# A change to a kernel

A Trainium2 kernel in Tile. Each change is traced through the code before it is run; then its result is given, and at the end why.

## The inputs

From the reference program:

~~~python
D_MODEL = 2048
BATCH = 1
SEQ = 256
DEPTH = 1
HEAD_DIM = 128
N_HEADS_A = 8
N_HEADS_B = 8
MIX_WIDTH = (N_HEADS_A + N_HEADS_B) * HEAD_DIM
KV_RANK = 256
IDX_HEADS = 16
IDX_DIM = 64
TOPK_MAX = 256
N_BUCKETS = 32
MAX_DISTANCE = 128
D_FF = 5632
CONV_WIDTH = 3
Q_BLOCK = 128
EPS = 1e-6
COL_SIZES = (
    N_HEADS_A * HEAD_DIM,
    KV_RANK,
    IDX_HEADS * IDX_DIM,
    IDX_DIM,
    IDX_HEADS,
    N_HEADS_B * HEAD_DIM,
    N_HEADS_B * HEAD_DIM,
    N_HEADS_B * HEAD_DIM,
    N_HEADS_B,
)
D_IN = sum(COL_SIZES)
kernel_name = 'hymba_dsa_fox_convffn_layer'
_drawn_inputs = setup_inputs
def setup_inputs(seed: int = 0) -> dict:
    key = jax.random.key(seed)
    ks = jax.random.split(key, 15)
    f32 = jnp.float32
    n = lambda k, s: jax.random.normal(k, s, f32)
    return {
        'x': n(ks[0], (BATCH, SEQ, D_MODEL)),
        'w_in': n(ks[1], (DEPTH, D_MODEL, D_IN)) * D_MODEL ** -0.5,
        'kv_norm_g': 1.0 + 0.02 * n(ks[2], (DEPTH, KV_RANK)),
        'w_uk': n(ks[3], (DEPTH, N_HEADS_A, HEAD_DIM, KV_RANK)) * KV_RANK ** -0.5,
        'w_uv': n(ks[4], (DEPTH, N_HEADS_A, KV_RANK, HEAD_DIM)) * KV_RANK ** -0.5,
        't5_table': 0.5 * n(ks[5], (N_BUCKETS, N_HEADS_A)),
        'fgate_b': 3.0 + 0.1 * n(ks[6], (DEPTH, N_HEADS_B)),
        'w_o': n(ks[7], (DEPTH, MIX_WIDTH, D_MODEL)) * MIX_WIDTH ** -0.5,
        'norm1_g': 1.0 + 0.02 * n(ks[8], (DEPTH, D_MODEL)),
        'norm2_g': 1.0 + 0.02 * n(ks[9], (DEPTH, D_MODEL)),
        'w_up': n(ks[10], (DEPTH, D_MODEL, 2 * D_FF)) * D_MODEL ** -0.5,
        'conv_w': 0.5 * n(ks[11], (DEPTH, CONV_WIDTH, 2 * D_FF)),
        'conv_b': 0.02 * n(ks[12], (DEPTH, 2 * D_FF)),
        'w_down': n(ks[13], (DEPTH, D_FF, D_MODEL)) * D_FF ** -0.5,
        'final_g': 1.0 + 0.02 * n(ks[14], (D_MODEL,)),
    }
def setup_inputs(seed=0):
    import zlib
    import numpy as np
    out = dict(_drawn_inputs(seed))
    spreads = {}
    factors = {'kv_norm_g': 8.0, 'fgate_b': 35.696, 'norm2_g': 4.828, 'conv_b': 4.455, 'final_g': 7.749}
    for name, (base, spread) in spreads.items():
        noise = np.random.default_rng([zlib.crc32(name.encode()), seed]).standard_normal(out[name].shape)
        drawn = base * np.exp(spread * noise) if base else spread * noise
        out[name] = __import__('jax').numpy.asarray(drawn.astype(out[name].dtype))
    for name, factor in factors.items():
        out[name] = (out[name] * factor).astype(out[name].dtype)
    return out
~~~

## The kernel

This version passes the check below.

~~~python
import math
from contextlib import ExitStack
import numpy as np
import concourse.bass as bass
import concourse.tile as tile
from concourse import mybir
from concourse._compat import with_exitstack
from concourse.masks import make_identity
F32 = mybir.dt.float32
F32R = mybir.dt.float32r
AF = mybir.ActivationFunctionType
ALU = mybir.AluOpType
T = 256
DM = 2048
KT = DM // 128
FF = 5632
FT = FF // 128
EPS = 1e-6
BIG = 1e30
HEADS = 8
NB, MAXD = 32, 128
G1, G2, GF, KVG, FB, CW, CB = 0, 16, 32, 48, 50, 51, 51 + 264
NVEC = CB + 88
NG = CW
WB = 4
MANUAL = ("PE",)
L_IX, L_TK = 14000, 5000
L_QK, L_SM, L_TP = 2600, 3200, 1900
@with_exitstack
def layer(ctx: ExitStack, tc: tile.TileContext, xT: bass.AP, vec: bass.AP, onehot: bass.AP,
          table: bass.AP, win: bass.AP, wkv: bass.AP, wo: bass.AP, wup: bass.AP, wdn: bass.AP,
          out: bass.AP):
    nc = tc.nc
    pe, act, dve, pool = nc.tensor, nc.scalar, nc.vector, nc.gpsimd
    PSUM = bass.MemoryType.PSUM
    const = ctx.enter_context(tc.tile_pool(name="const", bufs=1))
    wpool = ctx.enter_context(tc.tile_pool(name="weights", bufs=3))
    tmp = ctx.enter_context(tc.tile_pool(name="tmp", bufs=2))
    psa = ctx.enter_context(tc.tile_pool(name="psa", bufs=3, space=PSUM))
    psb = ctx.enter_context(tc.tile_pool(name="psb", bufs=5, space=PSUM))
    dram = ctx.enter_context(tc.tile_pool(name="dram", bufs=1, space=bass.MemoryType.DRAM))
    if MANUAL:
        ctx.enter_context(tc.manual_schedule(engines={getattr(mybir.EngineType, e) for e in MANUAL}))
    def f32(ap):
        return ap.bitcast(F32)
    vt = const.tile([128, NVEC], F32, name="vt")
    nc.scalar.dma_start(vt[:, :NG], vec[:, :NG])
    x_sb = const.tile([128, KT, T], F32, name="x_sb")
    xg = const.tile([128, KT, 2, T], F32R, name="xg")
    ident = const.tile([128, 128], F32, name="ident")
    ones = const.tile([128, 2], F32, name="ones")
    mhalf = const.tile([128, 2], F32, name="mhalf")
    def split(h, l, src, scale=None):
        if scale is None:
            act.activation(h, src, AF.Copy)
            dve.tensor_sub(l, src, f32(h))
        else:
            act.activation(h, src, AF.Copy, scale=scale)
            dve.scalar_tensor_tensor(l, src, scale, f32(h), op0=ALU.mult, op1=ALU.subtract)
    clock = [0.0]
    queue = []
    def step(job):
        try:
            job[0] = clock[0] + next(job[1])
        except StopIteration:
            queue.remove(job)
    def tick(ns):
        clock[0] += ns
        for job in list(queue):
            if job in queue and job[0] <= clock[0]:
                step(job)
    def later(gen, lag):
        job = [clock[0] + lag, gen]
        queue.append(job)
        return job
    def finish(*jobs):
        for job in jobs or list(queue):
            while job in queue:
                step(job)
    def halves(raw, n):
        for o in range(0, n, 1024):
            m = min(1024, n - o)
            wh = wpool.tile([128, 1024], F32R, name="wh", bufs=WB)
            wl = wpool.tile([128, 1024], F32R, name="wl", bufs=WB)
            split(wh[:, :m], wl[:, :m], raw[:, o:o + m])
            yield wh, wl
    def load(src, n):
        raw = wpool.tile([128, 2048], F32, name="raw")
        nc.sync.dma_start(raw[:, :n], src)
        return list(halves(raw, n))
    def mac(acc, wh, wl, r, first, last):
        pe.matmul(acc, wh, r, start=first, stop=False, skip_group_check=True)
        pe.matmul(acc[:, 0], wl, r[:, 0], start=False, stop=last, skip_group_check=True)
    def evict(acc):
        t = tmp.tile([128, T], F32, name="ev_t")
        act.activation(t, acc[:, 1], AF.Copy)
        return acc[:, 0], t
    def proj(srcs, rhs):
        acc = psa.tile([128, 2, T], F32, name="acc")
        n = sum(s.shape[-1] for s in srcs) // 128
        k = 0
        for s in srcs:
            for wh, wl in load(s, s.shape[-1]):
                for j in range(min(8, n - k)):
                    c = slice(j * 128, j * 128 + 128)
                    mac(acc, wh[:, c], wl[:, c], rhs(k), k == 0, k == n - 1)
                    k += 1
                    tick(325)
        return evict(acc)
    def xrhs(k):
        return xg[:, k]
    def scaled(ev, scale=None):
        a, t = ev
        u = tmp.tile([128, T], F32, name="ev_u", bufs=3)
        dve.tensor_add(u, a, t)
        if scale is not None:
            pool.tensor_mul(u, u, scale)
        return u
    def proj_in(i, scale=None):
        return scaled(proj([win[i]], xrhs), scale)
    def token_scale(sqsums, width):
        ps = psb.tile([128, 512], F32, name="att")
        for tt in range(2):
            for n, q in enumerate(sqsums):
                pe.matmul(ps[:, tt:tt + 1], q[:, tt * 128:tt * 128 + 128], ones[:, 0:1],
                          start=(n == 0), stop=(n == len(sqsums) - 1))
        v = tmp.tile([128, 2], F32, name="ts_v")
        dve.tensor_scalar(v, ps[:, 0:2], 1.0 / width, EPS, op0=ALU.mult, op1=ALU.add)
        r = tmp.tile([128, 2], F32, name="ts_r")
        e = tmp.tile([128, 2], F32, name="ts_e")
        pool.tensor_tensor(r, v, mhalf, op=ALU.pow)
        r2 = tmp.tile([128, 2], F32, name="ts_r2")
        dve.tensor_mul(e, r, r)
        dve.scalar_tensor_tensor(e, v, -0.5, e, op0=ALU.mult, op1=ALU.mult)
        dve.scalar_tensor_tensor(r2, e, 1.5, r, op0=ALU.add, op1=ALU.mult)
        return r2
    def along_free(r):
        ps = psb.tile([128, 512], F32, name="att")
        for tt in range(2):
            pe.matmul(ps[:, tt * 128:tt * 128 + 128], r[:, tt:tt + 1].to_broadcast([128, 128]), ident,
                      start=True, stop=True)
        return ps[:, :T]
    with ExitStack() as mctx:
        mixp = mctx.enter_context(tc.tile_pool(name="mixp", bufs=1))
        mix = mixp.tile([128, 16, 2, T], F32R, name="mix")
        with ExitStack() as actx:
            ap1 = actx.enter_context(tc.tile_pool(name="ap1", bufs=1))
            ap2 = actx.enter_context(tc.tile_pool(name="ap2", bufs=2))
            sq = ap1.tile([128, T], F32, name="sqsum")
            rs1 = ap1.tile([128, 2], F32, name="rs1")
            rb = ap1.tile([128, T], F32, name="rb")
            rbq = ap1.tile([128, T], F32, name="rbq")
            def squares(c):
                s4 = ap1.tile([128, 4, T], F32, name="s4", tag="e0")
                act.activation(s4, x_sb[:, 4 * c:4 * c + 4], AF.Square)
                p4 = sq if c == 0 else tmp.tile([128, T], F32, name="p4", bufs=1)
                dve.tensor_reduce(p4, s4.rearrange("p k t -> p t k"), axis=mybir.AxisListType.X, op=ALU.add)
                if c:
                    pool.tensor_add(sq, sq, p4)
            def norm1():
                yield 700
                dve.tensor_copy(rs1, token_scale([sq], DM))
                yield 1600
                ps = along_free(rs1)
                act.activation(rb, ps, AF.Copy)
                act.activation(rbq, ps, AF.Copy, scale=128.0 ** -0.5)
            accs = [psa.tile([128, 2, T], F32, name="acc") for _ in range(3)]
            accs.append(psb.tile([128, 2, T], F32, name="att"))
            evs = []
            for c in range(4):
                raw = wpool.tile([128, 2048], F32, name="raw")
                if c == 0:
                    for n in range(2):
                        nc.sync.dma_start(x_sb[:, 2 * n:2 * n + 2], xT[:, 2 * n:2 * n + 2])
                        nc.sync.dma_start(raw[:, n * 1024:n * 1024 + 1024], win[0][:, n * 1024:n * 1024 + 1024])
                    nc.sync.dma_start(vt[:, NG:], vec[:, NG:])
                    make_identity(nc, ident)
                    dve.memset(ones, 1.0)
                    dve.memset(mhalf, -0.5)
                else:
                    nc.sync.dma_start(x_sb[:, 4 * c:4 * c + 4], xT[:, 4 * c:4 * c + 4])
                    nc.sync.dma_start(raw, win[c])
                parts = []
                for n, p in enumerate(halves(raw, 2048)):
                    for k in (4 * c + 2 * n, 4 * c + 2 * n + 1):
                        split(xg[:, k, 0], xg[:, k, 1], x_sb[:, k], vt[:, G1 + k:G1 + k + 1])
                    parts.append(p)
                order = [(j, f) for j in range(4) for f in range(4)]
                if c == 3:
                    order = [(j, f) for f in range(4) for j in range(4)]
                    squares(3)
                    later(norm1(), 1300)
                for j, f in order:
                    wh, wl = parts[j // 2]
                    w = slice((j % 2 * 4 + f) * 128, (j % 2 * 4 + f) * 128 + 128)
                    mac(accs[f], wh[:, w], wl[:, w], xg[:, 4 * c + j], c + j == 0, c + j == 6)
                    tick(325)
                    if c == 3 and j == 3:
                        evs.append(evict(accs[f]))
                if c < 3:
                    squares(c)
            finish()
            identr = ap1.tile([128, 128], F32R, name="identr")
            act.activation(identr, ident, AF.Copy)
            tdd = dram.tile([HEADS, 128, 384], F32, name="tdd")
            def t5():
                oh = ap2.tile([NB, 384], F32, name="oh", tag="p")
                nc.scalar.dma_start(oh, onehot)
                tb = ap2.tile([NB, HEADS], F32, name="tb", tag="st")
                nc.scalar.dma_start(tb, table)
                yield 20000
                ps = psb.tile([128, 512], F32, name="att")
                pe.matmul(ps[:HEADS, :384], tb, oh, start=True, stop=True)
                td = ap2.tile([HEADS, 384], F32, name="td", tag="p")
                act.activation(td, ps[:HEADS, :384], AF.Copy)
                nc.scalar.dma_start(tdd[0:HEADS], td[:, None, :].to_broadcast([HEADS, 128, 384]))
            later(t5(), 0)
            s = scaled(evs[0], rb)
            kx = ap1.tile([128, 2, 2, T], F32R, name="kx")
            pool.memset(f32(kx), 0.0)
            split(kx[0:64, 0, 0], kx[0:64, 1, 0], s[0:64])
            nc.scalar.dma_start(f32(kx)[64:128, :, 1], f32(kx)[0:64, :, 0])
            sm = ap1.tile([128, T], F32, name="sm")
            dve.memset(sm, 0.0)
            dve.scalar_tensor_tensor(sm[64:80], s[64:80], 1.0 / 32.0, rb[64:80], op0=ALU.mult, op1=ALU.mult)
            tm = ap1.tile([128, 2, 128], F32, name="tm")
            nhl = ap1.tile([128, 2, T], F32R, name="nhl")
            def gates():
                G = slice(96, 104)
                gw = ap1.tile([128, 5, T], F32, name="gw", tag="e0")
                z, ab, y, y2, pl = (gw[G, n] for n in range(5))
                e = ab
                dve.tensor_scalar(z, s[G], vt[G, FB:FB + 1], None, op0=ALU.add)
                dve.tensor_scalar(y, z, -1.0, None, op0=ALU.mult)
                dve.tensor_tensor(ab, z, y, op=ALU.min)
                act.activation(e, ab, AF.Exp)
                dve.tensor_scalar(y2, e, 2.0, None, op0=ALU.add)
                dve.reciprocal(y, y2)
                dve.tensor_mul(y, y, e)
                dve.tensor_mul(y2, y, y)
                dve.tensor_scalar(pl, y2, 2.0 / 17, 2.0 / 15, op0=ALU.mult, op1=ALU.add)
                for n in (13, 11, 9, 7, 5, 3, 1):
                    dve.tensor_mul(pl, pl, y2)
                    dve.tensor_scalar(pl, pl, 2.0 / n, None, op0=ALU.add)
                dve.tensor_mul(pl, pl, y)
                dve.tensor_scalar(z, z, -1.0, 0.0, op0=ALU.mult, op1=ALU.max)
                dve.tensor_add(pl, pl, z)
                dve.memset(ab, 1.0)
                dve.tensor_tensor_scan(sm[G], ab, pl, 0.0, ALU.mult, ALU.add)
                split(nhl[:, 0], nhl[:, 1], sm)
                yield 12000
                ps = psb.tile([128, 512], F32, name="att")
                for tt in range(2):
                    pe.transpose(ps[:, tt * 128:tt * 128 + 128], sm[:, tt * 128:tt * 128 + 128], ident)
                act.activation(tm, ps[:, :256], AF.Copy)
            later(gates(), 0)
            av = ap1.tile([128, 4, T], F32, name="av", tag="e1")
            csq = [av[:, 2 + rt] for rt in range(2)]
            cT = ap1.tile([128, 2, 2, T], F32R, name="cT")
            for rt in range(2):
                dve.tensor_mul(av[:, rt], scaled(evs[1 + rt]), rb)
                act.activation(csq[rt], av[:, rt], AF.Square)
            def latent():
                r = token_scale(csq, 256)
                yield 1700
                rc = along_free(r)
                for rt in range(2):
                    dve.scalar_tensor_tensor(av[:, rt], av[:, rt], vt[:, KVG + rt:KVG + rt + 1], rc,
                                             op0=ALU.mult, op1=ALU.mult)
                    split(cT[:, rt, 0], cT[:, rt, 1], av[:, rt])
            later(latent(), 4000)
            sc = ap1.tile([128, 384], F32, name="sc")
            def causal(t, fill):
                v = t[:, 128:384].rearrange("p (b j) -> p b j", b=2)
                pool.affine_select(v, v, pattern=[[0, 2], [-1, 128]], compare_op=ALU.is_ge, fill=fill,
                                   base=0, channel_multiplier=1)
            def dots(i, qi):
                for tt in (1, 0):
                    nk = 128 + 128 * tt
                    d = psb.tile([128, 512], F32, name="att")
                    dv = d[:, :2 * nk].rearrange("p (a k) -> p a k", a=2)
                    ts = slice(tt * 128, tt * 128 + 128)
                    pe.matmul(dv, qi[:, 0, ts], kx[:, 0, :, :nk], start=True, stop=False)
                    pe.matmul(dv, qi[:, 0, ts], kx[:, 1, :, :nk], start=False, stop=False)
                    pe.matmul(dv, qi[:, 1, ts], kx[:, 0, :, :nk], start=False, stop=True)
                    rl = ap2.tile([128, 512], F32, name="rl", tag="kk", bufs=4)
                    act.activation(rl[:, :2 * nk], d[:, :2 * nk], AF.Relu)
                    o = sc[:, 0:256] if tt else sc[:, 256:384]
                    for a in range(2):
                        w = tm[:, tt, 64 + 2 * i + a:65 + 2 * i + a]
                        r = rl[:, a * nk:a * nk + nk]
                        if i == 0 and a == 0:
                            dve.tensor_scalar(o, r, w, None, op0=ALU.mult)
                        else:
                            dve.scalar_tensor_tensor(o, r, w, o, op0=ALU.mult, op1=ALU.add)
                yield 0
                if i == 7:
                    causal(sc, -3e38)
                    later(topk(), 1500)
            wk = ap1.tile([128, 384], F32, name="wk")
            m8 = ap1.tile([128, 16], F32, name="m8")
            mb = ap1.tile([128, 384], F32, name="mb")
            def topk():
                for r in range(8):
                    for tt in (1, 0):
                        c = slice(0, 256) if tt else slice(256, 384)
                        src = wk if r else sc
                        dve.max(m8[:, tt * 8:tt * 8 + 8], src[:, c])
                        dve.match_replace(wk[:, c], m8[:, tt * 8:tt * 8 + 8], src[:, c], -3e38)
                    yield L_TK
                dve.tensor_tensor(mb, wk, sc, op=ALU.is_equal)
                dve.tensor_scalar(mb, mb, -BIG, None, op0=ALU.mult)
            def query(i, u):
                qi = ap2.tile([128, 2, T], F32R, name="qk", bufs=4)
                split(qi[:, 0], qi[:, 1], u)
                return qi
            later(dots(0, query(0, scaled(evs[3]))), L_IX)
            for i in range(1, 8):
                later(dots(i, query(i, proj_in(3 + i))), max(2600, L_IX + (2000 - 5200) * i))
            pts = []
            for n in range(2):
                hl = ap1.tile([128, 2, 512], F32R, name=f"pt{n}", tag=f"e{n}")
                pool.memset(f32(hl)[:, :, :128], 0.0)
                pts.append((hl[:, 0], hl[:, 1]))
            count = [0]
            def head(q, k, comb, v, col, slot):
                lg = psb.tile([128, 512], F32, name="att")
                for tt in range(2):
                    ts = slice(tt * 128, tt * 128 + 128)
                    o = lg[:, tt * T:tt * T + T]
                    pe.matmul(o, q[:, 0, ts], k[:, 0], start=True, stop=False)
                    pe.matmul(o, q[:, 0, ts], k[:, 1], start=False, stop=False)
                    pe.matmul(o, q[:, 1, ts], k[:, 0], start=False, stop=True)
                p = ap2.tile([128, 384], F32, name="p")
                st = ap2.tile([128, 8], F32, name="st")
                for i, (o, n, w) in enumerate(((256, 256, 0), (0, 128, 256))):
                    pv = p[:, w:w + n]
                    dve.tensor_tensor_reduce(out=pv, in0=lg[:, o:o + n], in1=comb[:, w:w + n], op0=ALU.add,
                                             op1=ALU.min, scale=-1.0, scalar=3e38, accum_out=st[:, i:i + 1])
                    act.activation(pv, pv, AF.Exp, bias=st[:, i:i + 1], scale=-1.0,
                                   accum_out=st[:, 2 + i:3 + i])
                dve.reciprocal(st[:, 4:6], st[:, 2:4])
                dve.tensor_scalar(p[:, 0:256], p[:, 0:256], st[:, 4:5], None, op0=ALU.mult)
                dve.tensor_scalar(p[:, 256:384], p[:, 256:384], st[:, 5:6], None, op0=ALU.mult)
                yield L_SM
                tp = psb.tile([128, 512], F32, name="att")
                for dst, s_ in ((128, 128), (256, 256), (384, 0)):
                    pe.transpose(tp[:, dst:dst + 128], p[:, s_:s_ + 128], ident)
                ph, pl_ = pts[count[0] % 2]
                count[0] += 1
                split(ph[:, 128:], pl_[:, 128:], tp[:, 128:])
                yield L_TP
                o = psb.tile([128, 512], F32, name="att")
                n = 0
                for kt, w in ((0, 256), (1, 0)):
                    for a, b in ((0, ph), (0, pl_), (1, ph)):
                        pe.matmul(o[:, :T], v[:, a, kt, col:col + 128], b[:, w:w + 256],
                                  start=(n == 0), stop=(n == 5))
                        n += 1
                split(mix[:, slot, 0], mix[:, slot, 1], o[:, :T])
            kva = {}
            def keys_values(pr):
                (wh, wl), = load(wkv[pr], 1024)
                wh, wl = (w.rearrange("p (a m c) -> p a m c", a=2, m=2) for w in (wh, wl))
                yield 3000
                ks = []
                for hh in range(2):
                    c = slice(hh * 128, hh * 128 + 128)
                    o = psb.tile([128, 512], F32, name="att")
                    n = 0
                    for rt in range(2):
                        for w, b in ((wh, 0), (wh, 1), (wl, 0)):
                            pe.matmul(o[:, :T], w[:, 0, rt, c], cT[:, rt, b], start=(n == 0), stop=(n == 5))
                            n += 1
                    t = ap2.tile([128, 2, T], F32R, name="kk", tag="kk", bufs=4)
                    split(t[:, 0], t[:, 1], o[:, :T])
                    ks.append(t)
                    yield 1000
                o = psb.tile([128, 512], F32, name="att")
                for tt in range(2):
                    ts = slice(tt * 128, tt * 128 + 128)
                    n = 0
                    for rt in range(2):
                        for w, b in ((wh, 0), (wh, 1), (wl, 0)):
                            pe.matmul(o[:, tt * T:tt * T + T], cT[:, rt, b, ts], w[:, 1, rt, :],
                                      start=(n == 0), stop=(n == 5))
                            n += 1
                v = ap2.tile([128, 2, 2, 256], F32R, name="v")
                split(v[:, 0], v[:, 1], o.rearrange("p (a c) -> p a c", a=2))
                kva[pr] = (ks, v)
            nxt = 11
            for pr in range(4):
                accs = [psa.tile([128, 2, T], F32, name="acc") for _ in range(2)]
                for half in range(2):
                    for q_, (wh, wl) in enumerate(load(win[nxt + half], 2048)):
                        for j in range(4):
                            k = half * 8 + q_ * 4 + j
                            c = slice(j * 256, j * 256 + 256)
                            for tt in range(2):
                                ts = slice(tt * 128, tt * 128 + 128)
                                a = accs[tt][:, 0]
                                pe.matmul(a, xg[:, k, 0, ts], wh[:, c], start=(k == 0), stop=False)
                                pe.matmul(a, xg[:, k, 0, ts], wl[:, c], start=False, stop=False)
                                pe.matmul(a, xg[:, k, 1, ts], wh[:, c], start=False, stop=(k == KT - 1))
                            tick(650)
                nxt += 2
                v = ap2.tile([128, 2, 2, 256], F32R, name="v")
                for tt in range(2):
                    split(v[:, 0, tt], v[:, 1, tt], accs[tt][:, 0], rs1[:, tt:tt + 1])
                for hh in range(2):
                    h = 2 * pr + hh
                    nk = psb.tile([128, 512], F32, name="att")
                    sel = identr[:, 96 + h:97 + h].to_broadcast([128, 128])
                    pe.matmul(nk[:, :T], sel, nhl[:, 0], start=True, stop=False)
                    pe.matmul(nk[:, :T], sel, nhl[:, 1], start=False, stop=True)
                    cb = ap2.tile([128, 384], F32, name="comb")
                    for tt, w, n in ((1, 0, 256), (0, 256, 128)):
                        dve.tensor_scalar(cb[:, w:w + n], nk[:, :n], tm[:, tt, 96 + h:97 + h], None,
                                          op0=ALU.subtract)
                    causal(cb, -BIG)
                    qk = []
                    for scale in (rbq, rb):
                        qk.append(query(None, proj_in(nxt, scale)))
                        nxt += 1
                    later(head(qk[0], qk[1], cb, v, hh * 128, h), L_QK)
                    if h == 7:
                        kvj = later(keys_values(0), 0)
            jobs = []
            for pr in range(4):
                finish(kvj)
                ks, v = kva[pr]
                if pr < 3:
                    kvj = later(keys_values(pr + 1), 3000)
                for hh in range(2):
                    h = 2 * pr + hh
                    cb = ap2.tile([128, 384], F32, name="comb")
                    for w, n, j in ((0, 256, 0), (256, 128, 128)):
                        nc.scalar.dma_start(cb[:, w:w + n], bass.AP(
                            tensor=tdd.tensor, offset=tdd.offset + h * 128 * 384 + 127 + j,
                            ap=[[383, 128], [1, n]]))
                    pool.tensor_add(cb, cb, mb)
                    q = query(None, proj_in(nxt, rbq))
                    nxt += 1
                    jobs.append(later(head(q, ks[hh], cb, v, hh * 128, 8 + h), L_QK))
            wo_accs = [psa.tile([128, 2, T], F32, name="acc") for _ in range(2)]
            last = []
            for o in range(2):
                for n, (wh, wl) in enumerate(load(wo[o], 2048)):
                    for j in range(8):
                        k, c = 8 * n + j, slice(j * 128, j * 128 + 128)
                        if k >= 13:
                            finish(*jobs[:k - 7])
                        if k < 15:
                            mac(wo_accs[o], wh[:, c], wl[:, c], mix[:, k], k == 0, False)
                            tick(325)
                last.append((wh[:, 896:], wl[:, 896:]))
            finish()
            wo_evs = []
            for o in range(2):
                mac(wo_accs[o], *last[o], mix[:, 15], False, True)
                wo_evs.append(evict(wo_accs[o]))
        ssq = const.tile([128, T], F32, name="ssq")
        def residual(o, ev, first):
            u = scaled(ev)
            x = x_sb[:, o]
            dve.tensor_add(x, x, u)
            q = tmp.tile([128, T], F32, name="p4", bufs=1)
            act.activation(ssq if first else q, x, AF.Square)
            if not first:
                pool.tensor_add(ssq, ssq, q)
        for o in range(16):
            residual(o, wo_evs[o] if o < 2 else proj([wo[o]], lambda k: mix[:, k]), o == 0)
            split(xg[:, o, 0], xg[:, o, 1], x_sb[:, o], vt[:, G2 + o:G2 + o + 1])
    with ExitStack() as fctx:
        fp = fctx.enter_context(tc.tile_pool(name="fp", bufs=1))
        fw = fctx.enter_context(tc.tile_pool(name="fw", bufs=2))
        rb2 = fp.tile([128, T], F32, name="rb2")
        def norm2():
            r = token_scale([ssq], DM)
            yield 1600
            act.activation(rb2, along_free(r), AF.Copy)
        job = later(norm2(), 2600)
        g = fp.tile([128, FT, 2, T], F32R, name="g")
        us = [fp.tile([128, T + 2], F32, name=f"us{n}") for n in range(2)]
        for u in us:
            pool.memset(u[:, 0:2], 0.0)
        for i in range(FT):
            cs = []
            for b in range(2):
                f = 2 * i + b
                ev = proj([wup[f]], xrhs)
                finish(job)
                u = us[f % 2]
                pool.tensor_mul(u[:, 2:], scaled(ev), rb2)
                c = fw.tile([128, T], F32, name=f"conv{b}", bufs=2 - b)
                act.activation(c, u[:, 2:], AF.Identity, scale=vt[:, CW + 3 * f + 2:CW + 3 * f + 3],
                               bias=vt[:, CB + f:CB + f + 1])
                for j in (1, 0):
                    dve.scalar_tensor_tensor(c, u[:, j:j + T], vt[:, CW + 3 * f + j:CW + 3 * f + j + 1], c,
                                             op0=ALU.mult, op1=ALU.add)
                cs.append(c)
            act.activation(cs[0], cs[0], AF.Silu)
            pool.tensor_mul(cs[1], cs[0], cs[1])
            split(g[:, i, 0], g[:, i, 1], cs[1])
        for o in range(15):
            residual(o, proj([wdn[o][:, c:min(c + 2048, FF)] for c in (0, 2048, 4096)], lambda k: g[:, k]), o == 0)
            dve.tensor_scalar(x_sb[:, o], x_sb[:, o], vt[:, GF + o:GF + o + 1], None, op0=ALU.mult)
        acc = psa.tile([128, 2, T], F32, name="acc")[:, 0]
        k = 0
        for c in (0, 2048, 4096):
            n = min(2048, FF - c)
            for wh, wl in load(wdn[15][:, c:c + n], n):
                for j in range(min(8, FT - k)):
                    w = slice(j * 128, j * 128 + 128)
                    pe.matmul(acc, wh[:, w], g[:, k, 0], start=(k == 0), stop=False)
                    pe.matmul(acc, wh[:, w], g[:, k, 1], start=False, stop=False)
                    pe.matmul(acc, wl[:, w], g[:, k, 0], start=False, stop=(k == FT - 1))
                    k += 1
        x = x_sb[:, 15]
        dve.tensor_add(x, acc, x)
        q = tmp.tile([128, T], F32, name="p4", bufs=1)
        act.activation(q, x, AF.Square)
        rb3 = along_free(token_scale([ssq, q], DM))
        dve.tensor_scalar(x, x, vt[:, GF + 15:GF + 16], None, op0=ALU.mult)
        for a, b in ((0, 1), (1, 2), (2, 4), (4, 8), (8, 12), (12, 16)):
            dve.tensor_tensor(x_sb[:, a:b], rb3[:, None, :].to_broadcast([128, b - a, T]), x_sb[:, a:b], op=ALU.mult)
            nc.sync.dma_start(out[:, a:b], x_sb[:, a:b])
def _bucket(n):
    n = np.asarray(n)
    ex = NB // 2
    nf = np.maximum(n, 1).astype(np.float32)
    large = ex + (np.log(nf / np.float32(ex)) / np.float32(math.log(MAXD / ex))
                  * np.float32(NB - ex)).astype(np.int32)
    return np.where(n < ex, n, np.minimum(large, NB - 1))
def _layout(i):
    f = lambda n: np.asarray(i[n])
    asc = np.ascontiguousarray
    def tiles(w, n):
        k, c = w.shape
        return asc(w.reshape(k // 128, 128, c // n, n).transpose(2, 1, 0, 3).reshape(c // n, 128, k // 128 * n))
    def cols(v):
        return v.reshape(-1, 128).T
    w = f("w_in")[0]
    cut = np.cumsum([1024, 256, 1024, 64, 16, 1024, 1024, 1024])
    aq, akv, aiq, aik, aiw, bq, bk, bv, bf = np.split(w, cut, axis=1)
    misc = np.zeros((DM, 128), np.float32)
    misc[:, 0:64], misc[:, 64:80], misc[:, 96:104] = aik, aiw, bf
    bqt, bkt = tiles(bq, 128), tiles(bk, 128)
    bvt = tiles(bv, 256).reshape(4, 128, 2, 2048).transpose(0, 2, 1, 3)
    aiqt = tiles(aiq, 128)
    first = np.concatenate([tiles(misc, 128), tiles(akv, 128), aiqt[:1]])
    first = first.reshape(4, 128, 4, 4, 128).transpose(2, 1, 3, 0, 4).reshape(4, 128, 2048)
    parts = [first, aiqt[1:]]
    for p in range(4):
        parts += [bvt[p], bqt[2 * p:2 * p + 1], bkt[2 * p:2 * p + 1], bqt[2 * p + 1:2 * p + 2], bkt[2 * p + 1:2 * p + 2]]
    parts.append(tiles(aq, 128))
    win = asc(np.concatenate(parts))
    uk = f("w_uk")[0].reshape(4, 2, 128, 2, 128).transpose(0, 4, 3, 1, 2)
    uv = f("w_uv")[0].reshape(4, 2, 2, 128, 128).transpose(0, 3, 2, 1, 4)
    wkv = asc(np.stack([uk, uv], axis=2).reshape(4, 128, 1024))
    wo = f("w_o")[0]
    wo = tiles(np.concatenate([wo[1024:], wo[:1024]]), 128)
    def pairs(a):
        s = a.shape[:-1]
        return np.swapaxes(a.reshape(s + (2, FT, 128)), -3, -2).reshape(s + (2 * FF,))
    wup = tiles(pairs(f("w_up")[0]), 128)
    wdn = tiles(f("w_down")[0], 128)
    vec = np.zeros((128, NVEC), np.float32)
    vec[:, G1:G1 + 16], vec[:, G2:G2 + 16], vec[:, GF:GF + 16] = (
        cols(f("norm1_g")[0]), cols(f("norm2_g")[0]), cols(f("final_g")))
    vec[:, KVG:KVG + 2] = cols(f("kv_norm_g")[0])
    vec[96:104, FB] = f("fgate_b")[0]
    vec[:, CW:CW + 264] = pairs(f("conv_w")[0]).reshape(3, 88, 128).transpose(2, 1, 0).reshape(128, 264)
    vec[:, CB:CB + 88] = cols(pairs(f("conv_b")[0]))
    dist = np.maximum(255 - np.arange(384), 0)
    onehot = (np.arange(NB)[:, None] == _bucket(dist)[None]).astype(np.float32)
    xT = asc(f("x")[0].T.reshape(KT, 128, T).transpose(1, 0, 2))
    return {"xT": xT, "vec": vec, "onehot": onehot, "table": asc(f("t5_table")), "win": win, "wkv": wkv,
            "wo": wo, "wup": wup, "wdn": wdn}
def kernel(**inputs):
    import concourse.bacc as _bacc
    import concourse.tile as _tile
    from concourse.bass_utils import run_bass_kernel_spmd as _run
    arrays = _layout(inputs)
    nc = _bacc.Bacc("TRN2", target_bir_lowering=False, num_devices=1)
    args = [nc.dram_tensor(n, a.shape, mybir.dt.from_np(a.dtype), kind="ExternalInput").ap()
            for n, a in arrays.items()]
    args.append(nc.dram_tensor("out", (128, KT, T), F32, kind="ExternalOutput").ap())
    with _tile.TileContext(nc) as tc:
        layer(tc, *args)
    r = _run(nc, [arrays], core_ids=[0])
    got = r.results[0]["out"]
    return np.ascontiguousarray(got.transpose(2, 1, 0).reshape(1, T, DM))
~~~

## The check

Each version is built for the chip and then run in the instruction-level simulator with its race detector on. The run must end, and the outputs must be finite and agree with the reference within bounds. A version can fail by a data race, a semaphore race, a deadlock, NaN or inf, wrong values, a read of memory that it has not written, or a refusal by the build. The simulator fills memory that was never written with NaN and refuses most reads of bytes that still belong to an earlier tile. Tile gives a tile its slot at its first write; tiles of one tag take their slots in the order in which the code first writes them, while other ready work may be reordered; a deadlock over slots is found when the kernel is built. The race detector takes semaphore waits and drains, with what follows from them, as order. Queue order serves between TensorE's matmuls and transposes, except in the row-tile case below; on another engine it does not order a compute instruction's write after an earlier compute instruction's read, whatever the distance. It also counts as data races, when nothing orders them, two engines on one PSUM bank and 32-partition quadrant, reads included; two matmuls from different row tiles of one tiling mode into one bank and quadrant; and two Pool instructions in which different Q7 cores both read or both write the same 16 partitions, the cores being counted from each operand's start partition. A wait on an engine's compute instruction covers its earlier compute instructions. Most reads of SBUF or PSUM bytes last written under another tensor's name are refused, padding included.

## Change 1, to the kernel above

~~~diff
--- before.py
+++ after.py
@@ -24,6 +24,8 @@
 NG = CW
 WB = 4
 MANUAL = ("PE",)
+L_RS, L_LA, L_GT, L_N2 = 4000, 5000, 15000, 4500
+L_DT = 3600
 L_IX, L_TK = 14000, 5000
 L_QK, L_SM, L_TP = 2600, 3200, 1900
 @with_exitstack
@@ -248,7 +250,7 @@
                 dve.memset(ab, 1.0)
                 dve.tensor_tensor_scan(sm[G], ab, pl, 0.0, ALU.mult, ALU.add)
                 split(nhl[:, 0], nhl[:, 1], sm)
-                yield 12000
+                yield L_GT
                 ps = psb.tile([128, 512], F32, name="att")
                 for tt in range(2):
                     pe.transpose(ps[:, tt * 128:tt * 128 + 128], sm[:, tt * 128:tt * 128 + 128], ident)
@@ -262,13 +264,13 @@
                 act.activation(csq[rt], av[:, rt], AF.Square)
             def latent():
                 r = token_scale(csq, 256)
-                yield 1700
+                yield L_RS
                 rc = along_free(r)
                 for rt in range(2):
                     dve.scalar_tensor_tensor(av[:, rt], av[:, rt], vt[:, KVG + rt:KVG + rt + 1], rc,
                                              op0=ALU.mult, op1=ALU.mult)
                     split(cT[:, rt, 0], cT[:, rt, 1], av[:, rt])
-            later(latent(), 4000)
+            later(latent(), L_LA)
             sc = ap1.tile([128, 384], F32, name="sc")
             def causal(t, fill):
                 v = t[:, 128:384].rearrange("p (b j) -> p b j", b=2)
@@ -316,7 +318,7 @@
                 return qi
             later(dots(0, query(0, scaled(evs[3]))), L_IX)
             for i in range(1, 8):
-                later(dots(i, query(i, proj_in(3 + i))), max(2600, L_IX + (2000 - 5200) * i))
+                later(dots(i, query(i, proj_in(3 + i))), max(L_DT, L_IX + (2000 - 5200) * i))
             pts = []
             for n in range(2):
                 hl = ap1.tile([128, 2, 512], F32R, name=f"pt{n}", tag=f"e{n}")
@@ -448,17 +450,20 @@
                 for n, (wh, wl) in enumerate(load(wo[o], 2048)):
                     for j in range(8):
                         k, c = 8 * n + j, slice(j * 128, j * 128 + 128)
-                        if k >= 13:
-                            finish(*jobs[:k - 7])
-                        if k < 15:
+                        if k < 14:
+                            finish(*jobs[:max(0, k - 7)] or [None])
                             mac(wo_accs[o], wh[:, c], wl[:, c], mix[:, k], k == 0, False)
                             tick(325)
-                last.append((wh[:, 896:], wl[:, 896:]))
-            finish()
-            wo_evs = []
-            for o in range(2):
-                mac(wo_accs[o], *last[o], mix[:, 15], False, True)
-                wo_evs.append(evict(wo_accs[o]))
+                last.append((wh, wl))
+            wo_evs = [None] * 2
+            for k in (14, 15):
+                finish(jobs[k - 8])
+                for o, (wh, wl) in enumerate(last):
+                    c = slice((k - 8) * 128, (k - 7) * 128)
+                    mac(wo_accs[o], wh[:, c], wl[:, c], mix[:, k], False, k == 15)
+                    tick(325)
+                    if k == 15:
+                        wo_evs[o] = evict(wo_accs[o])
         ssq = const.tile([128, T], F32, name="ssq")
         def residual(o, ev, first):
             u = scaled(ev)
@@ -477,9 +482,9 @@
         rb2 = fp.tile([128, T], F32, name="rb2")
         def norm2():
             r = token_scale([ssq], DM)
-            yield 1600
+            yield L_RS
             act.activation(rb2, along_free(r), AF.Copy)
-        job = later(norm2(), 2600)
+        job = later(norm2(), L_N2)
         g = fp.tile([128, FT, 2, T], F32R, name="g")
         us = [fp.tile([128, T + 2], F32, name=f"us{n}") for n in range(2)]
         for u in us:
~~~

### Trace

1. The hunks, in order.
- Hunk 1 adds the constants `L_RS, L_LA, L_GT, L_N2` and `L_DT`.
- Hunk 2, `gates`: the yield goes from 12000 to 15000. It moves the transposes of `sm` (psb tag `att`) and the write of `tm`.
- Hunk 3, `latent`: start lag 4000 to 5000, yield 1700 to 4000. It moves the writes of `av` (tag `e1`) and `cT`.
- Hunk 4: the lower bound of the `dots` lag goes from 2600 to 3600. It touches the order on `tm`, `sc`, tags `qk`, `kk`, `att`.
- Hunk 5: the first two `wo` tiles are reordered, with a new `finish` argument; k = 14 and 15 are deferred. It touches `mix`, tags `wh`, `wl`, `acc`, `ev_t`.
- Hunk 6, `norm2`: start lag 2600 to 4500, yield 1600 to 4000. It moves the write of `rb2`.

2. The clock. The lags are trace-time numbers that decide program order, from which dependencies are drawn. Let C be the clock after the first `finish()`. `later(t5(), 0)`, `later(gates(), 0)`, `later(latent(), ...)` and `later(dots(0, ...), L_IX)` are all queued at C, since no `tick` lies between them. Each `proj_in` gives 16 ticks of 325, which is 5200. In `tick`, jobs are stepped in queue order: t5, gates, latent, dots0.

3. Is `tm` still written before its first read? The writer is the last line of `gates`: `act.activation(tm, ps[:, :256], AF.Copy)`. The reader is in the first step of `dots`: `w = tm[:, tt, 64 + 2 * i + a:65 + 2 * i + a]`, used by `dve.tensor_scalar(o, r, w, None, op0=ALU.mult)`.
- The first step of `gates` runs at the first tick, C+325, and `step` sets `job[0] = clock[0] + next(job[1])`.
- Before the change: due at 325 + 12000 = 12325, stepped at tick 38, C+12350. `dots(0)` is due at 14000, stepped at tick 44, C+14300. The write precedes the read.
- After the change: due at 325 + 15000 = 15325, stepped at tick 48, C+15600 (tick 47 is 15275, too early). `L_IX` stays 14000, so `dots(0)` still runs at tick 44.
- No `finish` lies in the `for i in range(1, 8)` loop that could pull `gates` forward.
So `dots(0)` is traced four ticks before the only write of `tm`. Its reads of `tm[:, 1, 64:65]`, `tm[:, 1, 65:66]`, `tm[:, 0, 64:65]` and `tm[:, 0, 65:66]` have no earlier writer. A read followed by a write in program order makes the ScalarE write wait for the VectorE reads, so the reads see no data of `tm` on any schedule. Nothing else writes `tm`: the memset is on `sm`, and the tile is only declared with `ap1.tile([128, 2, 128], F32, name="tm")`. This is a read of memory not yet written.

4. What follows from it. Since a tile gets its slot at its first write, the read touches a tile that holds nothing under its name. What the builder does on such a read is not printed. If the read were let through as NaN, `sc` would be NaN from i = 0, a = 0 on, because the later heads add onto `o`, and `topk` would inherit it. The read itself comes first.

5. The remaining `dots` jobs. `dots(i)` is queued at 5200·i with lag max(3600, 14000 − 3200·i): i = 1 due at 16000, i = 2 at 18000, i = 3 at 20000, i = 4 at 24400, i = 7 at 40000. From i = 1 on they follow the `tm` write at 15600, and the order 0 to 7 holds. Tag `qk` has 4 slots: `query(4)` is written at 20800, after `dots(0)` to `dots(3)` have been traced, so a slot is free. `dots(7)` falls in the pr = 0 loop (36400 to 46800), at about 40300. `topk` then starts near 41800 and needs nine steps about 5000 apart, ending near 84000. The B-head loop lasts 4 × (10400 + 4 × 5200) = 124800, so `mb` is written well before `pool.tensor_add(cb, cb, mb)`.

6. `latent`. First step at tick 16, C+5200; second due at 9200, stepped at 9425. `csq` is written before the job is queued. `pts[1]` takes tag `e1` at 36400, after the last access to `av`; `cT` is first read in `keys_values(0)`, far later. The compute part of `gates`, which uses tag `e0`, still runs at C+325. This hunk closes.

7. Hunk 5, the `finish` argument. `*jobs[:max(0, k - 7)] or [None]` unpacks the whole `or` expression. For k ≤ 7 it is `finish(None)`: `jobs` is `(None,)`, which is truthy, and `while job in queue` is false, so nothing runs. For k = 8 it finishes `jobs[0]`, the writer of `mix[:, 8]`; for k = 13, `jobs[:6]` includes `jobs[5]`, the writer of slot 13. Slots 0 to 7 come from the B heads, whose last job needs 2600 + 3200 + 1900 and is passed by the 41600 of ticks in the A loop. `finish(jobs[6])` and `finish(jobs[7])` precede k = 14 and 15.

8. Hunk 5, weights and flags. `last` holds the n = 1 halves; the column slice is 768:896 for k = 14 and 896:1024 for k = 15, matching j = 6 and 7. The four `wh`/`wl` allocations of the two loads fit `WB = 4`, provided the earlier slots are released: the last `keys_values(3)` was finished at `finish(kvj)` for pr = 3. `start` is set only at k = 0 and `stop` at k = 15, each accumulator in its own bank; two of three `acc` slots are held. Two `ev_t` tiles fill `bufs=2` and are consumed by `residual` for o = 0, 1 before the `proj` of o = 2 evicts. The bare `finish()` is gone, but head jobs 0 to 7 are all finished by name, and the other jobs ended earlier.

9. Hunk 6. `norm2` takes its first step at 4550 inside the first `proj`, and `finish(job)` forces the write of `rb2` before `pool.tensor_mul(u[:, 2:], scaled(ev), rb2)`. The larger lag changes only where `along_free` is traced.

10. Weighing. Hunks 3 to 6 keep every writer ahead of its reader. Hunk 2 puts the write of `tm` at tick 48, behind the read by `dots(0)` at tick 44, and this holds on every schedule because it is fixed in program order. It is met early, in the indexer, before any output. The forecast is a refused read of unwritten memory; a refusal by the builder for a tile read before it has a slot, or NaN in `sc`, are the less likely forms of the same fault.

Verdict before the run: it reads memory that it has not written, or goes out of bounds (chance of passing: 3 in 100).

### Result

The version read memory that it had not written, or went out of bounds.

~~~text
RuntimeError: Attempt to read data for sbuf tensor tm_370 (id: 56) accessed memory that's uninitialized
~~~

## Trying a fix

Step 3 found it: `tm_370` is `tm`, read by `dots(0)` at C+14300 and written by `gates` only at C+15600, because `L_GT` is 15000 while `L_IX` stayed 14000. Raising `L_IX` restores writer before reader and keeps the longer gate lag.

~~~diff
--- before.py
+++ after.py
@@ -27,5 +27,5 @@
 L_RS, L_LA, L_GT, L_N2 = 4000, 5000, 15000, 4500
 L_DT = 3600
-L_IX, L_TK = 14000, 5000
+L_IX, L_TK = 16000, 5000
 L_QK, L_SM, L_TP = 2600, 3200, 1900
 @with_exitstack
~~~

`dots(0)` now runs at C+16250, after the `tm` write at C+15600. The next jobs fall due at 18000, 20000 and 22000; `dots(4)` stays at 24400, so the order on `sc` holds. `query(4)` at 20800 still finds the first `qk` slot used, since `dots(0)` precedes it, and `topk` keeps its start. A second fault hidden in the reordered `wo` part is the main risk, but its counts of slots and its finished jobs close. Chance of passing: 91 in 100.

The patched version passed the check.

The pass confirms that with `L_IX` at 16000 no read of `tm` precedes its write, and it shows no second fault; the patched version was not run on a chip. The patch cures the fault and keeps the change's own lines as written. It gives up the earlier places of `dots(0)` to `dots(3)`, which fall due 2000 later. Hunks 3 to 6 passed only together. The write leads `dots(0)` by two ticks, on constants alone.

## Why change 1 failed

The deciding rule comes from the code: `tick` steps a job once its due time has passed, which fixes program order, and a read traced before its writer does not wait for it. Before the change, `yield 12000` put the write at tick 38, ahead of tick 44. A chip would be harmed too (not run): indexer heads 0 and 1 would be weighted by stale SBUF bytes, which pass through `sc` into `mb`.

The trace in hindsight. Step 3 decided it, and both its tick counts hold. Step 5 has two false places. It gives the pr = 0 loop as 36400 to 46800, but that is only its `v` part; the whole pass lasts 31200 and ends at 67600, and `dots(7)` still falls in it. The other is "`topk` then starts near 41800". `dots(7)` runs at 40300, its `yield 0` defers `later(topk(), 1500)` to the next tick, 40950, so `topk` is due at 42450, first runs at 42900 and ends at 84500; the conclusion on `mb` stands. Step 4 left open what the builder does with such a read; the result settles that the build accepted it and the simulator refused the read. Step 9 is too narrow in saying that the larger lag changes only where `along_free` is traced: `L_N2` also moves `token_scale([ssq], DM)` from 2600 to 4550 after the job is queued, which is harmless because `ssq` is already written. The trace named no second fault, and the lines of hunks 3 to 6 stand unchanged in the patched version.

To carry over. Where a kernel orders its instructions by trace-time lags, a changed lag that moves a write of a tile later, or a read of it earlier, needs a recount of the tick of that write against the tick of the first job that reads what it wrote, including jobs whose lag was not edited.
